# A change to a kernel

A Trainium2 kernel in Tile. Each change is traced through the code before it is run; then its result is given, and at the end why.

## The inputs

From the reference program:

~~~python
D_MODEL = 1024
BATCH = 1
SEQ = 512
DEPTH = 1
HG_HEADS = 4
HG_HD = 128
HG_WIDTH = HG_HEADS * HG_HD
HG_CHUNK = 64
NSA_HEADS = 8
NSA_KV_HEADS = 2
NSA_HD = 64
NSA_GROUP = NSA_HEADS // NSA_KV_HEADS
NSA_WIDTH = NSA_HEADS * NSA_HD
NSA_KV_WIDTH = NSA_KV_HEADS * NSA_HD
N_BRANCH = 3
CMP_BLOCK = 32
CMP_STRIDE = 16
CMP_HIDDEN = 256
SLC_BLOCK = 64
SLC_TOPK = 16
SLC_Q_CHUNK = 64
WIN = 512
WIN_Q_BLOCK = 128
MIX_WIDTH = HG_WIDTH + NSA_WIDTH
ROPE_DIM = NSA_HD // 4
ROPE_THETA = 500000.0
D_FF = 2816
CONV_W = 3
EPS = 1e-6
NEG = -1e30
IN_SIZES = [HG_WIDTH] * 4 + [NSA_WIDTH] + [NSA_KV_WIDTH] * 6 + [N_BRANCH * NSA_HEADS]
IN_COLS = sum(IN_SIZES)
kernel_name = "hymba_hgrn2_nsa_convffn_adaln"
_drawn_inputs = setup_inputs
def setup_inputs(seed: int = 0) -> dict:
    key = jax.random.key(seed)
    ks = jax.random.split(key, 24)
    f32 = jnp.float32
    def nrm(k, shape, s):
        return jax.random.normal(k, shape, f32) * s
    return {
        "x": nrm(ks[0], (BATCH, SEQ, D_MODEL), 1.0),
        "c": nrm(ks[1], (BATCH, D_MODEL), 1.0),
        "positions": (jnp.arange(SEQ, dtype=jnp.int32)[None]
                      + jax.random.randint(ks[2], (BATCH, 1), 0, 4096, dtype=jnp.int32)),
        "w_ada": nrm(ks[3], (DEPTH, D_MODEL, 6 * D_MODEL), D_MODEL ** -0.5),
        "b_ada": nrm(ks[4], (DEPTH, 6 * D_MODEL), 0.02),
        "norm1_g": 1.0 + nrm(ks[5], (DEPTH, D_MODEL), 0.02),
        "w_in": nrm(ks[6], (DEPTH, D_MODEL, IN_COLS), D_MODEL ** -0.5),
        "lb_logits": nrm(ks[7], (DEPTH + 1, HG_WIDTH), 1.0),
        "hg_norm_g": 1.0 + nrm(ks[8], (DEPTH, HG_HD), 0.02),
        "q_norm_g": 1.0 + nrm(ks[9], (DEPTH, NSA_HD), 0.02),
        "k_norm_g": 1.0 + nrm(ks[10], (DEPTH, N_BRANCH, NSA_HD), 0.02),
        "pe_cmp": nrm(ks[11], (DEPTH, 2, CMP_BLOCK, NSA_HD), 0.02),
        "w_cmp1": nrm(ks[12], (DEPTH, 2, CMP_BLOCK * NSA_HD, CMP_HIDDEN), (CMP_BLOCK * NSA_HD) ** -0.5),
        "w_cmp2": nrm(ks[13], (DEPTH, 2, CMP_HIDDEN, NSA_HD), CMP_HIDDEN ** -0.5),
        "w_out": nrm(ks[14], (DEPTH, MIX_WIDTH, D_MODEL), MIX_WIDTH ** -0.5),
        "norm2_g": 1.0 + nrm(ks[15], (DEPTH, D_MODEL), 0.02),
        "w_up": nrm(ks[16], (DEPTH, D_MODEL, 2 * D_FF), D_MODEL ** -0.5),
        "conv_w": nrm(ks[17], (DEPTH, CONV_W, 2 * D_FF), CONV_W ** -0.5),
        "conv_b": nrm(ks[18], (DEPTH, 2 * D_FF), 0.02),
        "w_down": nrm(ks[19], (DEPTH, D_FF, D_MODEL), D_FF ** -0.5),
    }
def setup_inputs(seed=0):
    import zlib
    import numpy as np
    out = dict(_drawn_inputs(seed))
    spreads = {}
    factors = {'norm1_g': 6.484,
     'hg_norm_g': 8.0,
     'q_norm_g': 8.0,
     'k_norm_g': 8.0,
     'pe_cmp': 64.0,
     'norm2_g': 17.031,
     'conv_b': 19.956}
    for name, (base, spread) in spreads.items():
        noise = np.random.default_rng([zlib.crc32(name.encode()), seed]).standard_normal(out[name].shape)
        drawn = base * np.exp(spread * noise) if base else spread * noise
        out[name] = __import__('jax').numpy.asarray(drawn.astype(out[name].dtype))
    for name, factor in factors.items():
        out[name] = (out[name] * factor).astype(out[name].dtype)
    return out
~~~

## The kernel

This version passes the check below. Parts that the changes do not touch are left out, as marked.

~~~python
from contextlib import ExitStack
import numpy as np
import concourse.bass as bass
import concourse.tile as tile
from concourse import mybir
from concourse._compat import with_exitstack
F32 = mybir.dt.float32
F32R = mybir.dt.float32r
BF16 = mybir.dt.bfloat16
I32 = mybir.dt.int32
U8 = mybir.dt.uint8
AF = mybir.ActivationFunctionType
# ... lines 13 to 21 left out
NFF = FF // P
# ... lines 23 to 29 left out
NJ = NFF // 2
NQ = NJ // 2 + 1
ORDERS = [[(q, e) for q in range(NQ - 2) for e in es] + [(q, e) for e in (0, 1) for q in (NQ - 2, NQ - 1)]
# ... lines 33 to 92 left out
def hybrid_layer_kernel(ctx: ExitStack, tc: tile.TileContext, d: dict, out: bass.AP, dbg=None):
    nc = tc.nc
    ve, sc, gp, pe, sp = nc.vector, nc.scalar, nc.gpsimd, nc.tensor, nc.sync
# ... lines 96 to 129 left out
    def dump(name, ap):
        if dbg is not None:
            o = nc.dram_tensor("dbg_" + name, ap.shape, F32, kind="ExternalOutput").ap()
            sp.dma_start(o, f32(ap))
# ... lines 134 to 144 left out
    out_view = out.rearrange("b (i p) c -> p (b i) c", p=P)
# ... lines 146 to 170 left out
    for a in range(2):
        loads += [load(f"d{'ab'[a]}{q}", [min(2, NJ - 2 * q), D],
                       (slice(None), wd_view[:, 4 * q + a:min(4 * q + a + 3, NFF):2])) for q in range(NQ)]
    for q in range(NQ):
        loads += [load(f"d{n}{q}", [min(2, NJ - 2 * q), 512],
                       (slice(None), wd_view[:, 4 * q + a:min(4 * q + a + 3, NFF):2, 512:D])) for a, n in ((0, "x"), (1, "y"))]
    issued = []
    def issue():
        if len(issued) < len(loads):
# ... lines 180 to 184 left out
            for sl, src in pieces:
                sp.dma_start(raw[sl], src)
# ... lines 187 to 212 left out
    def piece(g=False):
        name, _, _ = loads[taken[0] - 1] if ahead_raw else loads[taken[0]]
        if not ahead_raw:
# ... lines 216 to 218 left out
            elif name.startswith("up"):
                ahead_raw.extend(raw[:, s] for s in range(2))
            elif raw.shape[1] == 4 and raw.shape[2] == 256:
# ... lines 222 to 225 left out
        raw = ahead_raw.pop(0)
        ahead.append(form(raw) if name.startswith("up") else parts(raw, None, g))
    ahead_raw = []
    def next_parts(more=True, g=False):
        if not ahead:
            piece(g)
        w = ahead.pop(0)
# ... lines 233 to 236 left out
    sp.dma_start(crow, d["c"].rearrange("b (k p) -> (b k) p", p=P))
# ... lines 238 to 249 left out
    def load_ada():
        k = len(ada)
        r = []
        for half in range(2):
            t = G([4, 2, P], s="ada")
            for e in range(2):
                sp.dma_start(t[:, :, e], ada_first[:, 4 * half:4 * half + 4, e, k * P:(k + 1) * P])
# ... lines 257 to 259 left out
    def load_x():
        xs.append(G([D], s="x"))
        sp.dma_start(xs[-1], x_view[:, len(xs) - 1])
    raw_f = []
    raw_q = []
    def load_q():
# ... lines 266 to 268 left out
        sp.dma_start(issued[k // 4][:, k % 4], win_view[:, k, 2048:2560])
        raw_q.append(issued[k // 4][:, k % 4])
    def load_f():
# ... lines 272 to 275 left out
        sp.dma_start(raw_f[-1], win_view[:, 2 * k:2 * k + 2, 512:768])
# ... lines 277 to 281 left out
    def load_small():
        sp.dma_start(posi, d["positions"].rearrange("b (i p) -> p (b i)", p=P))
        sp.dma_start(gains[:, 0], d["q_norm_g"][0].partition_broadcast(P))
        sp.dma_start(gains[:, 1:4], d["k_norm_g"][0].partition_broadcast(P))
        sp.dma_start(hgg, d["hg_norm_g"].rearrange("b e -> e b"))
# ... lines 287 to 358 left out
    def ada_col(k):
        t, one = arow.pop(k)
# ... lines 361 to 403 left out
        sc.activation(lbv, lbv, AF.Tanh, scale=0.5)
# ... lines 405 to 444 left out
        sc.activation(co, ang, AF.Sin, scale=0.5)
# ... lines 446 to 481 left out
        sc.activation(sq, xs[i], AF.Square, accum_out=ss1[:, i:i + 1])
# ... lines 483 to 524 left out
    def each(f):
        while True:
            f()
            yield
    steps = {"X": each(load_x), "A": each(load_ada), "Q": each(load_q), "F": each(load_f), "M": each(load_small), "I": each(issue),
             "B": each(lambda: sp.dma_start(cb[:, C_LMASK:], d["consts"][:, C_LMASK:])), "G": each(piece),
             "Z": each(lambda: warm_up(1)), "V": vector_rows(), "T": tables}
# ... lines 532 to 544 left out
    for row in FIRST:
        for step in row.split():
            next(steps[step], None)
# ... lines 548 to 585 left out
    def norm(n):
        (src, st, ct, dup, _, _), r = n
# ... lines 588 to 592 left out
        ve.tensor_tensor(rt.rearrange("p t g (f e) -> p t g f e", f=2), swap,
                         st.rearrange("p t (f e) -> p t f e", f=2).unsqueeze(2).to_broadcast([P, t, g, 2, 8]), ALU.mult)
# ... lines 595 to 601 left out
    def prep(steps):
        for step in steps:
            for f, u in [(w[0], w[1:]) for w in step.split()]:
                if f == "s":
                    units[u] = squares(makers[u[0]](int(u[1])))
                elif f == "r":
                    root(units[u])
                elif f == "n":
                    norm(units[u])
                elif f == "f":
                    units[u][0][4](units[u])
                else:
                    units[u][0][5](units.pop(u))
# ... lines 615 to 622 left out
        sc.activation(th, a, AF.Tanh, scale=0.5)
# ... lines 624 to 630 left out
        sc.activation(th, a, AF.Tanh, scale=0.5)
# ... lines 632 to 724 left out
    sp.dma_start(perow, d["pe_cmp"].rearrange("b v (m r) e -> (b v m) (r e)", r=2))
    for r in range(2):
        sp.dma_start(w2[:, :, r], w2_view[:, 0])
    sp.dma_start(w2[:, :, 2], w2_view[:, 1])
# ... lines 729 to 840 left out
    def expo(u, st):
        i, h, bs = u
        if h is None:
            sc.activation(st, st, AF.Exp)
            return st
        pt, mx = st
# ... lines 847 to 855 left out
    def weigh(u, st):
        i, h, bs = u
        if h is None:
            cmp_norm(i, st)
            return st
        if h % 2 == 0:
            first[0] = st[0]
            return st[0]
        pt, su = st
# ... lines 865 to 868 left out
        for a, p_ in enumerate((first[0], pt)):
            for e, b in enumerate(bs):
# ... lines 871 to 900 left out
    def values(i, h, bs, even, odd):
# ... lines 902 to 904 left out
        for e, b in enumerate(bs):
# ... lines 906 to 910 left out
    def attention(beside):
        us = attn_units()
        n = len(us)
        st = {}
        four = []
        for s in range(n + LAG + VLAG):
            if s < n:
                st[s] = scores(us[s])
            yield
            if 0 <= s - LAG < n:
                st[s - LAG] = flip(us[s - LAG], st[s - LAG])
            if s < n:
                st[s] = expo(us[s], st[s])
            if 0 <= s - 1 < n:
                st[s - 1] = weigh(us[s - 1], st[s - 1])
# ... lines 926 to 929 left out
            if us[v][1] is None:
                cmp_values(us[v][0], st.pop(v))
                continue
            four.append((us[v], st.pop(v)))
# ... lines 934 to 939 left out
            elif len(four) == 2:
# ... lines 941 to 1050 left out
    def hg_value_odd():
# ... lines 1052 to 1056 left out
        def flip_out():
            h, v = vts.pop()
# ... lines 1059 to 1098 left out
    def hg_flip(i):
        on = ons.pop(i)
# ... lines 1101 to 1115 left out
    def ada_load():
        if len(aws) < len(ada_rows):
# ... lines 1118 to 1121 left out
            sp.dma_start(raw, ada_view[:, k, s * D:(s + 1) * D])
            aws.append(raw)
    aw_ = [None]
    def ada_sums():
        for n, (s, k) in enumerate(ada_rows):
# ... lines 1127 to 1139 left out
    def ada_row(s):
        acc = aacc.pop(s)
# ... lines 1142 to 1147 left out
        sp.dma_start(adr[s - 3].rearrange("(g c) -> g c", g=4), row[0:P:32])
    def ada_gate(s, res):
        acc = aacc.pop(s)
# ... lines 1151 to 1155 left out
        for c in range(0, D, 512):
            ps = PS()
            for n, t in enumerate(hls.pop(0)):
# ... lines 1159 to 1172 left out
    def cols_load():
        r = TMP([16, P], tag="acol")
        sp.dma_start(r, adr.rearrange("s (k p) -> (s k) p", p=P))
# ... lines 1176 to 1182 left out
    def ada_last(s, res):
        for q in range(2):
# ... lines 1185 to 1188 left out
            sp.dma_start(acc[0:1], d["b_ada"][:, c0:c0 + 512])
            for k in range(KT):
                raw = raws[:, k % 2]
                sp.dma_start(raw, ada_view[:, k, c0:c0 + 512])
# ... lines 1193 to 1228 left out
    sp.dma_start(gt1, d["b_ada"][0, 2 * D:3 * D].partition_broadcast(P))
# ... lines 1230 to 1256 left out
    for row in ORDER:
        for step in row:
            next(streams[step], None)
# ... lines 1260 to 1271 left out
    def out_sum(i, half):
        cols = slice(half * 512, half * 512 + 512)
        tt = TMP([P, T])
        ve.tensor_tensor(tt, ohs.pop((i, half)), gt1[:, cols], ALU.mult)
        ve.tensor_tensor(x1[i][:, cols], x1[i][:, cols], tt, ALU.add)
        sq = TMP([P, T], tag="sq")
        sc.activation(sq, x1[i][:, cols], AF.Square, accum_out=ss2[:, i, half:half + 1])
# ... lines 1279 to 1287 left out
    def h2_flip(i):
        hx = hxs.pop(i)
        for half in range(2):
            hps[half] = PS()
            for k in range(4):
                kk = half * 4 + k
                pe.transpose(hps[half][:, k * P:(k + 1) * P], hx[:, kk * P:(kk + 1) * P], ident)
    h2t = {}
    def h2_scale(half):
        t = h2t[half] = TMP([P, 4, P], tag="h2t")
        for k in range(4):
            kk = half * 4 + k
            pk = hps[half][:, k * P:(k + 1) * P]
            if half:
                ve.tensor_scalar(t[:, k], pk, a2[:, kk:kk + 1], sh2[:, kk:kk + 1], ALU.mult, ALU.add)
            else:
                sc.activation(t[:, k], pk, AF.Identity, bias=sh2[:, kk:kk + 1], scale=a2[:, kk:kk + 1])
    def h2_split(i):
        if not h2T:
            h2T.extend((G([2, T], F32R, s="h2h"), G([2, T], F32R, s="h2l")) for _ in range(KT // 2))
        sl = slice(i * P, (i + 1) * P)
        for q, (hi, lo) in enumerate(h2T):
            split(hi[:, :, sl], lo[:, :, sl], h2t[q // 2][:, q % 2 * 2:q % 2 * 2 + 2])
    cv = cst.tile([P, 176], F32, name="cv")
    crws = []
    def conv_load():
        cw = d["conv_w"].rearrange("b j (k p) -> (b j k) p", p=P)
        for r in range(2):
            crw = TMP([88, P], tag="crow")
            if r == 0:
                sp.dma_start(crw, cw[0:88])
            else:
                sp.dma_start(crw[0:44], cw[88:132])
                sp.dma_start(crw[44:88], d["conv_b"].rearrange("b (k p) -> (b k) p", p=P))
            crws.append(crw)
    def conv_weights():
        for r, crw in enumerate(crws):
            ps = PS()
            pe.transpose(ps[:, 0:88], crw, ident[0:88, 0:88])
            ve.tensor_copy(cv[:, r * 88:(r + 1) * 88], ps[:, 0:88])
    for i in range(NT):
        x1.append(G([D], s="x1"))
        sp.dma_start(x1[i], x_view[:, i])
    next(gate1)
    hg_mix(0)
    next(gate1)
    hg_mix(1)
    out_mm(0, 0, KN)
    cols_sum(acol)
    hg_flip(0)
    hg_mix(2)
    hg_mix(3)
    out_mm(1, 0, KN)
    for _ in gate1:
        pass
    out_weights("oh", 0, 0)
    out_mm(2, 0, KN)
    hg_flip(1)
    hg_flip(2)
    out_mm(3, 0, KN)
    out_mm(0, 0, KH)
    hg_flip(3)
    out_weights("on", 1, 4)
    out_weights("oh", 1, 0)
    out_sum(0, 0)
    out_mm(1, 0, KH)
    out_sum(1, 0)
    conv_load()
    out_mm(2, 0, KH)
    out_sum(2, 0)
    out_mm(3, 0, KH)
    out_sum(3, 0)
    gT = []
    us = {}
    ys = {}
    wts = {}
    def up_mm(st, sl, ks=range(KT)):
        if st not in us:
            us[st] = PS("u")
            if st not in wts:
                wts[st] = next_parts(st < nst - 2)
        hi, lo = wts[st]
# ... lines 1370 to 1376 stand in the diff
        c = s * NFF + f
        y = TMP([P, T], tag="y")
        sc.activation(y, u, AF.Identity, bias=cv[:, 132 + c:133 + c], scale=cv[:, 88 + c:89 + c])
# ... lines 1380 to 1388 stand in the diff
    gQ = {}
    evens = {}
    work = []
    h1, h2 = slice(0, 256), slice(256, 512)
    pk34 = hbm.tile([P, NJ, 2, 2, 256], F32, name="pk34")
    pk22 = hbm.tile([P, NJ, 2, 256], F32, name="pk22")
    def step(n):
        for _ in range(min(n, len(work))):
            fn, *a = work.pop(0)
            fn(*a)
    def g_parts(f, y):
        j, odd = divmod(f, 2)
        tt = ve.tensor_tensor
        if not odd:
            gP[j] = G([2, 2, 256], F32R, s="gP")
            s4 = G([4, 256], s="s4")
            work.extend([(split, gP[j][:, 0, 0], gP[j][:, 0, 1], y[:, h1]),
                         (tt, s4[:, 2], y[:, h1], y[:, h2], ALU.subtract)])
            evens[0] = y, s4
            return
        e, s4 = evens.pop(0)
        s12, s34 = s4[:, 0:2], s4[:, 2:4]
        gQ[j] = G([2, 2, 256], F32R, s="gQ")
        st22 = TMP([P, 2, 256], F32R, tag="st22")
        st34 = G([2, 2, 256], F32R, s="st34")
        work.extend([(tt, s12[:, 0], e[:, h2], y[:, h2], ALU.add),
                     (tt, s12[:, 1], s12[:, 0], e[:, h1], ALU.subtract),
                     (tt, s34[:, 1], y[:, h1], s12[:, 1], ALU.subtract),
                     (split, gQ[j][:, 0, 0], gQ[j][:, 0, 1], y[:, h1]),
                     (split, st22[:, 0], st22[:, 1], y[:, h2]),
# ... lines 1419 to 1424 stand in the diff
        sc.dma_start(pk34[:, j], f32(st34))
    keep = {}
    S34 = {}
    A22 = {}
    rest = []
    srcs = {}
    def sum_a(q):
        raw = take(f"da{q}")
        b11, b12 = raw[:, :, 0:512], raw[:, :, 512:D]
        keep[q] = G([raw.shape[1], 512], s="keep")
        ve.tensor_tensor(keep[q], b12, b11, ALU.subtract)
        srcs[q] = b11, keep[q], None
    def sum_b(q):
        raw = take(f"db{q}")
        b21, b22 = raw[:, :, 0:512], raw[:, :, 512:D]
        ve.tensor_tensor(keep[q], b22, keep[q], ALU.subtract)
        srcs[q] = keep[q], b21, lambda: ve.tensor_tensor(keep[q], b21, keep[q], ALU.subtract)
    def sum_c(q):
        b12, b22 = take(f"dx{q}"), take(f"dy{q}")
        ve.tensor_tensor(b12, b22, b12, ALU.subtract)
        srcs[q] = b12, b22, None
    def forms():
        for n, sum_ in enumerate((sum_a, sum_b, sum_c)):
            for k, (q, e) in enumerate(ORDERS[n > 0]):
                if q not in [z for z, _ in ORDERS[n > 0][:k]]:
                    for z in (q, q + 1) if q == NQ - 2 else (q,):
                        if z < NQ and not (q == NQ - 1):
                            sum_(z)
                    if k == 0:
                        yield None
                w = form(srcs[q][e])
                if q in [z for z, _ in ORDERS[n > 0][:k]] and srcs[q][2]:
                    srcs[q][2]()
                yield w
        for q in range(NQ):
            yield form(keep[q])
    def load_s34(j):
        if j < NJ:
            S34[j] = G([2, 2, 256], F32R, s="S34")
            sp.dma_start(f32(S34[j]), pk34[:, j])
    def load_a22(q):
        n = min(2, NJ - 2 * q)
        A22[q] = G([n, 2, 256], F32R, s="A22")
        sp.dma_start(f32(A22[q]), pk22[:, 2 * q:2 * q + n])
    def load_rest():
        rest.append(G([D], s="rest"))
        sp.dma_start(rest[-1], x1d[:, len(rest) - 1])
    def stat(n, j, a):
        sl = slice(a * P, a * P + P)
        t = {1: lambda: gP[j][:, 0], 5: lambda: gP[j][:, 1], 2: lambda: gQ[j][:, 0], 6: lambda: gQ[j][:, 1],
             7: lambda: S34[j][:, :, 0], 3: lambda: S34[j][:, :, 1], 4: lambda: A22[j // 2][:, j % 2]}[n]()
        return t[:, 0, sl], t[:, 1, sl]
    def product(bank, n, q, w, start=False, rows=False):
        hi, lo = w
        bs = range(min(2, NJ - 2 * q))
        for a, b in [(a, b) for a in range(2) for b in bs] if rows else [(a, b) for b in bs for a in range(2)]:
            mm3(bank[a], *stat(n, 2 * q + b, a), hi[:, b], lo[:, b], start and q + b == 0, False)
    ready = []
    source = forms()
    def sums_first():
        if next(source, None) is not None:
            raise AssertionError
    def look():
        w = next(source, False)
        if w is None:
            w = next(source)
        if w is not False:
            ready.append(w)
    def dn_out(acc, i, half, c0=0, c1=512):
        cols = slice(half * 512 + c0, half * 512 + c1)
        t = TMP([P, T])[:, 0:c1 - c0]
        ve.tensor_tensor(t, acc[:, c0:c1], gt2[:, cols], ALU.mult)
        ve.tensor_tensor(t, t, rest[i][:, cols], ALU.add)
        sp.dma_start(out_view[:, i, cols], t)
    gt2 = wp.tile([P, D], F32, tag="xin", name="gt2", bufs=1)
    ada2 = ada_last(5, gt2)
    lo_half, hi_half, full = slice(0, 256), slice(256, 512), slice(0, 512)
    nst = 2 * NFF
    for i in range(NT):
        out_mm(i, 1, KN + KH)
        if i == 0:
            conv_weights()
        if i:
            h2_flip(i - 1)
            wts[i - 1] = next_parts(False)
        out_sum(i, 1)
        sc.dma_start(x1d[:, i], x1[i])
        out_norm(i)
        if i:
            h2_scale(0)
            h2_scale(1)
        out_scale(i)
        if i:
            h2_split(i - 1)
    up_mm(0, lo_half)
    up_mm(1, lo_half)
    h2_flip(3)
    h2_scale(0)
    h2_scale(1)
    h2_split(3)
    up_mm(2, lo_half)
    up_mm(0, hi_half)
    piece()
    up_mm(1, hi_half)
    up_mm(2, hi_half)
    piece()
    up_post(0)
    for st in range(3, nst):
        up_mm(st, full)
        if st >= nst - 2:
            look()
        up_post(st - 2)
# ... lines 1537 to 1557 stand in the diff
    def end_b():
        for a in range(2):
            ve.tensor_tensor(bV[a], bR[a], w5[a], ALU.add)
# ... lines 1561 to 1601 stand in the diff
        t = TMP([P, T])
        ve.tensor_tensor(t, bR[a], gt2[:, lead], ALU.mult)
        ve.tensor_tensor(rest[2 + a][:, lead], rest[2 + a][:, lead], t, ALU.add)
    for bank, a, cols in ((bS[0], 0, lead), (bS[1], 1, slice(0, 256)), (bV[0], 1, slice(256, 512))):
        for n, (hi, lo, j) in enumerate(ws):
# ... lines 1607 to 1613 stand in the diff
    import concourse.bacc as bacc
    from concourse.bass_utils import run_bass_kernel_spmd
    nc = bacc.Bacc("TRN2", target_bir_lowering=False, num_devices=1, dynamic_dma_scratch_size=SCRATCH)
    arrays, d = {}, {}
    for name in _INS + ["consts"]:
        a = shape_constants() if name == "consts" else np.ascontiguousarray(inputs[name])
        arrays[f"in_{name}"] = a
        d[name] = nc.dram_tensor(f"in_{name}", a.shape, mybir.dt.from_np(a.dtype), kind="ExternalInput").ap()
    out = nc.dram_tensor("out_x", (1, T, D), F32, kind="ExternalOutput").ap()
    with tile.TileContext(nc) as tc:
        hybrid_layer_kernel(tc, d, out)
    r = run_bass_kernel_spmd(nc, [arrays], core_ids=[0])
    return r.results[0]["out_x"]
~~~

## The check

Each version is built for the chip and then run in the instruction-level simulator with its race detector on. The run must end, and the outputs must be finite and agree with the reference within bounds. A version can fail by a data race, a semaphore race, a deadlock, NaN or inf, wrong values, a read of memory that it has not written, or a refusal by the build. The simulator fills memory that was never written with NaN and refuses most reads of bytes that still belong to an earlier tile. Tile gives a tile its slot at its first write; tiles of one tag take their slots in the order in which the code first writes them, while other ready work may be reordered; a deadlock over slots is found when the kernel is built. The race detector takes semaphore waits and drains, with what follows from them, as order. Queue order serves between TensorE's matmuls and transposes, except in the row-tile case below; on another engine it does not order a compute instruction's write after an earlier compute instruction's read, whatever the distance. It also counts as data races, when nothing orders them, two engines on one PSUM bank and 32-partition quadrant, reads included; two matmuls from different row tiles of one tiling mode into one bank and quadrant; and two Pool instructions in which different Q7 cores both read or both write the same 16 partitions, the cores being counted from each operand's start partition. A wait on an engine's compute instruction covers its earlier compute instructions. Most reads of SBUF or PSUM bytes last written under another tensor's name are refused, padding included.

## Change 1, to the kernel above

~~~diff
--- before.py
+++ after.py
@@ -1370,7 +1370,7 @@
         for k in ks:
             mm3(us[st][:, sl], hi[:, k], lo[:, k], h2T[k // 2][0][:, k % 2, sl], h2T[k // 2][1][:, k % 2, sl], k == 0,
                 k == KT - 1)
-    def up_post(st):
+    def up_post(st, silu=True):
         f, s = divmod(st, 2)
         u = us.pop(st)
         step(3)
@@ -1380,9 +1380,9 @@
         ve.scalar_tensor_tensor(y[:, 1:], u[:, :T - 1], cv[:, 44 + c:45 + c], y[:, 1:], ALU.mult, ALU.add)
         ve.scalar_tensor_tensor(y[:, 2:], u[:, :T - 2], cv[:, c:c + 1], y[:, 2:], ALU.mult, ALU.add)
         ys[s] = y
-        if s == 0:
+        if s == 0 and silu:
             sc.activation(y, y, AF.Silu)
-        else:
+        if s:
             ve.tensor_tensor(ys[0], ys[0], y, ALU.mult)
             g_parts(f, ys[0])
     gP = {}
@@ -1419,6 +1419,7 @@
                      (split, gP[j][:, 1, 0], gP[j][:, 1, 1], s12[:, 0]),
                      (split, gQ[j][:, 1, 0], gQ[j][:, 1, 1], s12[:, 1]),
                      (split, st34[:, 0], st34[:, 1], s34),
+                     (lambda: None,),
                      (park, j, st22, st34)])
     def park(j, st22, st34):
         sc.dma_start(pk22[:, j], f32(st22))
@@ -1537,21 +1538,17 @@
         if st % 3:
             next(ada2, None)
     look()
-    up_post(nst - 2)
+    up_post(nst - 2, False)
     bR, bW, bS, bV = ([PS("dn") for _ in range(2)] for _ in range(4))
     def phase(n, xb, x, yb, y, done, each):
-        seen = set()
-        for q, e in ORDERS[n > 0]:
-            w = ready.pop(0)
-            product((xb, yb)[e], (x, y)[e], q, w, n == 0)
-            if q not in seen:
-                seen.add(q)
-                each(q)
+        for k, (q, e) in enumerate(ORDERS[n > 0]):
+            product((xb, yb)[e], (x, y)[e], q, ready.pop(0), n == 0)
             if (q, e) == (NQ - 1, 0):
                 if n < 2:
                     sums_first()
                 done()
             look()
+            each(k)
     def end_a():
         for a in range(2):
             sc.copy(bS[a], bR[a])
@@ -1561,41 +1558,48 @@
     def end_c():
         for a in range(2):
             ve.tensor_tensor(bW[a], bR[a], w5[a], ALU.add)
-    def each_a(q):
-        if q == 0:
+    def each_a(k):
+        if k == 0:
+            sc.activation(ys[0], ys[0], AF.Silu)
+        elif k == 1:
             up_post(nst - 1)
+        elif k % 2 and k < 9:
+            step(3)
         else:
-            step(3)
-            load_s34(q - 1)
-    def each_b(q):
-        load_s34(q + NQ - 1)
+            load_s34(k // 2 - 1)
+    def each_b(k):
+        if k % 2:
+            load_s34(k // 2 + NQ - 2)
+        elif k == 10:
+            load_s34(NJ - 1)
     def gate(q):
         ve.tensor_tensor(keep[q], keep[q], gt2[:, 0:512].unsqueeze(1).to_broadcast(list(keep[q].shape)), ALU.mult)
-    def each_c(q):
-        if q in (1, 2):
+    def each_c(k):
+        if k in (0, 1, 2, 3):
             load_rest()
-        if q in (2, 3):
-            gate(q + 2)
-        if q in (3, 4):
-            dn_out(bS[q - 3], q - 3, 0)
-        load_a22(q)
+        if k in (4, 6):
+            gate(k // 2 + 2)
+        if k in (5, 7):
+            dn_out(bS[k // 2 - 2], k // 2 - 2, 0)
+        if k % 2 == 0:
+            load_a22(k // 2)
+        if k > 9:
+            dn_out(bW[k - 10], k - 8, 1)
     phase(0, bR, 1, bW, 5, end_a, each_a)
     w5 = [TMP([P, T], tag="w5") for _ in range(2)]
     for a in range(2):
         sc.copy(w5[a], bW[a])
     phase(1, bR, 6, bS, 2, end_b, each_b)
     phase(2, bR, 7, bV, 3, end_c, each_c)
-    outs = [(bV[0], 0, 1), (bV[1], 1, 1), (bW[0], 2, 1), (bW[1], 3, 1)]
     lead = slice(0, 512)
     ws = []
     for q in range(NQ):
         w = ready.pop(0)
-        if q < 2:
-            load_rest()
         if q < NQ - 2:
             product(bR, 4, q, w, rows=q == NQ - 3)
             look()
-            dn_out(*outs[q])
+            if q < 2:
+                dn_out(bV[q], q, 1)
         else:
             ws += [(hi[:, b], lo[:, b], 2 * q + b) for hi, lo in [w] for b in range(min(2, NJ - 2 * q))]
     for a in range(2):
@@ -1607,7 +1611,7 @@
             mm3(bank[:, cols], *stat(4, j, a), hi[:, cols], lo[:, cols], n == 0, n == len(ws) - 1)
         t = rest[2 + a][:, cols]
         ve.tensor_tensor(t, bank[:, cols], t, ALU.add)
-        sp.dma_start(out_view[:, 2 + a, cols], t)
+        (sc if cols.start == 0 and a else sp).dma_start(out_view[:, 2 + a, cols], t)
 _INS = ["x", "c", "positions", "w_ada", "b_ada", "norm1_g", "w_in", "lb_logits", "hg_norm_g", "q_norm_g",
         "k_norm_g", "pe_cmp", "w_cmp1", "w_cmp2", "w_out", "norm2_g", "w_up", "conv_w", "conv_b", "w_down"]
 def kernel(**inputs):
~~~

### Trace

1. The diff, hunk by hunk.
 - `up_post(st, silu=True)`: the gate `Silu` on `y` can be skipped; `if s:` replaces `else:`. Touches the tiles named "y".
 - `g_parts`: a no-op entry `(lambda: None,)` goes into `work` ahead of `(park, j, st22, st34)`.
 - `up_post(nst - 2, False)`: the Silu of stage 42 is deferred.
 - `phase`: `each` is called for every k, after `done()` and `look()`, no longer once per new q before them.
 - `each_a`: k=0 Silu, k=1 `up_post(43)`, odd k<9 `step(3)`, otherwise `load_s34(k // 2 - 1)`.
 - `each_b`, `each_c`: new indices for the S34, A22 and rest loads, for `gate` and for `dn_out`. `bW` is output at k 10 and 11.
 - Last loop: `load_rest` leaves, and only `dn_out(bV[q], q, 1)` stays.
 - Final stores: one (a=1, columns starting at 0) moves to the ACT queue.

2. Constants. The offset 132 = 3·44 in `cv` fixes 2·NFF = 44, so NFF = 22, NJ = 11, NQ = 6, nst = 44. `ORDERS[n]` holds 4·2 + 4 = 12 entries: k 0..7 cover q 0..3, k=8 is (4,0), k=9 is (5,0), k=10 is (4,1), k=11 is (5,1).

3. Deferred Silu. Is `ys[0]` still stage 42's tile at k=0? `ys[s] = y` with s=0 sets it in `up_post(42)`. `up_post(43)` at k=1 sets `ys[1]`, then multiplies `ys[0]`. The Silu at k=0 is traced before that multiply, so Tile orders the two engines by the tile dependency. Closed.

4. PSUM at k=1. Stage 43's `u` is now read after the first writes of both `bR` and `bW`: four dn banks plus one u bank, out of eight. `PS` is left out, so its tag limits are not visible. `bS` and `bV` are first written in phases 1 and 2, after `us.pop(43)` has been read. Nothing printed makes a cycle.

5. The `work` queue. An even f adds two entries. An odd f adds: three `tt`, split `gQ` 0, split `st22`, split `gP` 1, split `gQ` 1, split `st34`, the no-op, `park`. That is 10, formerly 9. Is `(lambda: None,)` callable as popped? `fn, *a = work.pop(0)` gives an empty `a`, and `fn()` runs. Legal, but it uses one unit of `step`.

6. First trips. Stage 1 ends with 2 entries. Stage 2 pops 2. Stage 3 pops none and adds 10. Stage 4 leaves 7. Stage 5 leaves 4, adds 2, makes 6. Stage 6 leaves 3: park(0) and the two entries of j=1. Stage 7 pops those 3 and adds 10. The pattern is steady, 12 entries per 12 units. The parts a pair needs are written before its odd half reads `s4`. In a middle trip `st34` of pair j is written at stage 4j+6 and parked at 4j+7. The next `st34` write comes at 4j+10, so one slot would be enough.

7. The last trip. `up_post(39)` leaves the 10 entries of j=9. Stage 40 leaves 7. Stage 41 leaves 4 + 2 = 6. `up_post(42, False)` leaves 3. In phase 0, k=1 runs `up_post(43)`: its `step(3)` empties the queue (park(9) and two entries), then `g_parts(21, ...)` adds 10 for j=10.

8. Who drains these ten? `elif k % 2 and k < 9` holds for k = 3, 5, 7.
 - k=3: the three `tt`.
 - k=5: split `gQ` 0, split `st22`, split `gP` 1.
 - k=7: split `gQ` 1, split `st34`, the no-op.
 Nine units are gone and `park(10)` is still queued. k=9 and k=11 fall into the `else` branch, which only loads.

9. Can another call run it? `step` is called in `up_post` and in `each_a` only. No `up_post` follows stage 43. `each_b`, `each_c`, the `end_*` functions and the last loop do not call it. From phase 0 to the final stores the diff and the printed lines show the calls that can touch `work`. The former `each_a` gave 5·3 = 15 units for 9 entries; the new one gives 9 units for 10. So `sc.dma_start(pk22[:, 10], ...)` and `sc.dma_start(pk34[:, 10], ...)` are never issued.

10. Are those bytes read? `each_b` at k=10: `load_s34(NJ - 1)` is `load_s34(10)`. `j < NJ` holds, so `sp.dma_start(f32(S34[10]), pk34[:, 10])` reads the DRAM tile's last block. `load_a22(5)` at `each_c` k=10 has n = min(2, 1) = 1 and reads `pk22[:, 10:11]`, unwritten as well. `pk34` and `pk22` are allocated once and written only in `park`. The blocks 0..9 were written, 10 was not. These reads are of memory nothing wrote, and would feed NaN to `stat(7, 10, a)` and `stat(3, 10, a)`.

11. S34 indices. `each_a` loads k=2→0, 4→1, 6→2, 8→3, 9→3, 10→4, 11→4; `each_b` loads 1→4, 3→5, 5→6, 7→7, 9→8, 10→10, 11→9. Blocks 3 and 4 are loaded repeatedly into new tiles. A replaced tile has no reader, so its release depends on its DMA alone. Every j 0..10 is present before phase 2. The slot count of "S34" is left out, so a slot cycle can neither be shown nor closed; wasteful, but no wrong data by itself.

12. `each_c`. Four `load_rest` at k 0..3 precede `dn_out` of rows 0, 1 at k 5, 7. `gate(4)` and `gate(5)` run at k 4, 6, while `form(keep[4])` comes after all twelve phase 2 forms; each look advances one. `load_a22(k // 2)` gives 0..5. `dn_out(bW[0], 2, 1)` and `dn_out(bW[1], 3, 1)` at k 10, 11 follow `end_c` at k=9, which writes `bW`, and phase 2 multiplies into `bR` and `bV` only.

13. `bV` and the final stores. `dn_out(bV[0], 0, 1)` and `dn_out(bV[1], 1, 1)` precede the reuse of `bV[0]` as a product bank, a tile dependency. The moved store starts from ACT, which the Trainium skill's DMA page counts as HWDGE like SP; the operands are DRAM and SBUF, and the four output ranges are disjoint.

14. Weighing. The missing `park(10)` is certain on every schedule, since Python fixes the entry count before anything is scheduled. It is met at the phase 1 load of `pk34[:, 10]`, before any product uses the NaN. The repeated S34 loads are only a possible slot problem. Forecast: the run is refused for a read of never-written memory at block 10 of the parked forms.

Verdict before the run: it reads memory that it has not written, or goes out of bounds (chance of passing: 4 in 100).

### Result

The version produced NaN or inf.

~~~text
NonfiniteError: pk34_3607 has 131072 nan elements, 100%
~~~

## Trying a fix

Steps 8 to 10 found it: pk34 has 11 blocks, and the 131072 NaN elements are one whole block, 128·2·2·256, the unparked block 10. A repair must supply the tenth unit before `each_b`; stepping at k=9 does so and keeps the no-op spacing.

~~~diff
--- before.py
+++ after.py
@@ -1564,5 +1564,5 @@
         elif k == 1:
             up_post(nst - 1)
-        elif k % 2 and k < 9:
+        elif k % 2:
             step(3)
         else:
~~~

Units at k=3, 5, 7 and 9 total twelve for ten entries, so park(10) is issued in phase 0 and both DRAM blocks precede their loads. The gP and gQ splits keep their places. The repeated S34 loads at k=9 and k=11 disappear, which lowers slot demand; block 4 is still loaded twice, in `each_a` and `each_b`. A hidden race or a slot wait in left-out code is the remaining risk. Chance of passing: 87 in 100.

The patched version passed the check.

The run bears out that the calls of `step(3)` in `each_a` at k=3, 5, 7 and 9 drain `work` (the fifth, at k=11, finds it empty) and that the block 4 still loaded twice breaks nothing in the check; the patched version was not run on a chip. The patch cures the fault and gives up only the loads that `each_a` made at k=9 and k=11, both repeats. The try's "before `each_b`" is stricter than needed: park(10) has to be issued only before `each_b` loads block 10 at its k=10. A step earlier in `each_b`, or leaving the no-op out, would also issue it in time; no run shown tested either.

## Why change 1 failed

The deciding rule is that a Python queue must be drained before its last product is read. It comes from the code; the NaN fill is the checker's. Before the change, `step(3)` ran for every q after the first, so the nine entries of the last pair had more units than they needed.

A chip would be harmed too (not run): the block would hold whatever DRAM held, and enter the products as pair 10's forms.

The trace in hindsight. The forecast was right about the cause. Steps 7 to 10 decided it and hold.

Step 13 is false in "the four output ranges are disjoint": the final loop lists three banks and so makes three stores. Step 4 is also false on the first writes: `end_a` copies into `bS` at k=9 of phase 0, and `end_b` writes `bV` at k=9 of phase 1. Both still come after `up_post(43)` at k=1, so its conclusion stands.

Step 14's "the run is refused" words the end differently from the message, which reports NaN contents, as step 10 said they would be.

Step 11's doubt about a slot cycle from the repeated S34 loads is settled: the failing version was built and simulated, and a deadlock over slots would have been found in the build. Steps 4 and 11 left slot counts open because `PS` and the "S34" count are not printed.

To carry over. When a change adds an entry to a work queue or narrows the condition that drains it, count entries against pops for the last item, where no later stage drains the rest, and check that its final store runs before the load that reads it.
